# A change to a kernel

A Trainium2 kernel in Tile. Each change is traced through the code before it is run; then its result is given, and at the end why.

## The inputs

From the reference program:

~~~python
D_MODEL = 1024
BATCH = 1
SEQ = 256
DEPTH = 1
PLE_DIM = 256
N_DIFF_HEADS = 8
DIFF_HEAD_DIM = 64
DIFF_V_DIM = 2 * DIFF_HEAD_DIM
N_RET_HEADS = 4
RET_KEY_DIM = 128
RET_VAL_DIM = 2 * RET_KEY_DIM
D_FF = 4 * D_MODEL
Q_BLOCK = 128
RET_CHUNK = 128
EPS = 1e-6
DIFF_QK_W = N_DIFF_HEADS * 2 * DIFF_HEAD_DIM
DIFF_V_W = N_DIFF_HEADS * DIFF_V_DIM
RET_QK_W = N_RET_HEADS * RET_KEY_DIM
RET_V_W = N_RET_HEADS * RET_VAL_DIM
IN_SPLITS = (DIFF_QK_W, DIFF_QK_W, DIFF_V_W,
             RET_QK_W, RET_QK_W, RET_V_W, RET_V_W,
             D_MODEL, D_MODEL)
D_IN = sum(IN_SPLITS)
N_MIXERS = 2
MLSTM_HEADS = 4
MLSTM_DQK = D_MODEL // (2 * MLSTM_HEADS)
MLSTM_DV = D_MODEL // MLSTM_HEADS
MLSTM_QK = MLSTM_HEADS * MLSTM_DQK
MLSTM_V = MLSTM_HEADS * MLSTM_DV
MLSTM_IN = 2 * MLSTM_QK + 2 * MLSTM_V + 2 * MLSTM_HEADS
CHUNK = 64
SCONV_WIDTH = D_MODEL
CONV_K = 3
D_FF_2 = 2816
_drawn_inputs = setup_inputs
def setup_inputs(seed=0):
    out = dict(first_inputs(seed))
    for name, value in second_inputs(seed + 1).items():
        if name != "x":
            out[name + "_2"] = value
    return out
def setup_inputs(seed=0):
    import zlib
    import numpy as np
    out = dict(_drawn_inputs(seed))
    spreads = {}
    factors = {'lam_k1': 3.012,
     'lam_q2': 3.145,
     'g_diff_sub': 4.529,
     'g_ple': 29.309,
     'l0_mlstm_head_norm_2': 5.396,
     'l0_norm_ffn_2': 4.13,
     'l0_ffn_conv_b_2': 4.197,
     'final_norm_2': 8.725,
     'g_ret_sub': 6.646}
    for name, (base, spread) in spreads.items():
        noise = np.random.default_rng([zlib.crc32(name.encode()), seed]).standard_normal(out[name].shape)
        drawn = base * np.exp(spread * noise) if base else spread * noise
        out[name] = __import__('jax').numpy.asarray(drawn.astype(out[name].dtype))
    for name, factor in factors.items():
        out[name] = (out[name] * factor).astype(out[name].dtype)
    return out
~~~

## The kernel

This version passes the check below. Parts that the changes do not touch are left out, as marked.

~~~python
import math
from contextlib import ExitStack
import numpy as np
import concourse.bass as bass
import concourse.tile as tile
from concourse import mybir
from concourse._compat import with_exitstack
F32 = mybir.dt.float32
F32R = mybir.dt.float32r
ACTF = mybir.ActivationFunctionType
ALU = mybir.AluOpType
AXX = mybir.AxisListType.X
P = 128
T = 256
D = 1024
EPS = 1e-6
LAM_INIT = 0.8 - 0.6 * math.exp(-0.3 * 0)
LNEXP = "natural_log_exp_and_others"
NBUF = 6
NRAW = 4
NWARM = 9
NRAWUP = 2
JOINT = (("q0", "k0"), ("wo0", "wo1"), ("f1_0", "f1_1"), ("pg0", "pg1"), ("mq0", "mk0"), ("mw0", "mw1"), ("ug0", "uv0"))
NUP = 2816 // 256
NPAR = 65 + 176 + 2
PAD = 32
GAINS = [
# ... lines 28 to 30 left out
def _plan():
    slabs = []
    index = {}
    def slab(name, w, k0, nk, cl):
        index[name] = len(slabs)
        slabs.append((name, w, k0, nk, cl))
    for j in (0,):
        slab("q0", "w_in", 0, 8, 0)
        slab("k0", "w_in", 0, 8, 1024)
    for j in range(4):
# ... lines 41 to 82 left out
def _rows(slab):
    name, w, k0, nk, cl = slab
    return ((0, 1), (2, 3, 4), (5, 6, 7)) if name == "mv0" else (tuple(range(nk // 2)), tuple(range(nk // 2, nk)))
def _width(slab):
    return 264 if slab[0] == "mv0" else 2048 // slab[3]
def _place(name):
    n = name[0:2]
    if n == "dn" or name in ("va0", "va1", "vr2", "vr3", "gr1", "mv1", "mv2"):
        return 1, 1
    if n in ("va", "vr", "gr", "mv", "mo"):
        return 3, 3
    if n == "wp":
        return 0, 2
    return 3, 1
def _steps(ks, m):
    ks = list(ks)
    cuts = {(4, 0): (2, 2), (4, 1): (1, 3), (2, 0): (2,), (2, 1): (2,), (3, 0): (1, 2), (3, 1): (3,)}[len(ks), m]
    steps = []
    for n in cuts:
        steps += [(q, k) for q in range(3) for k in ks[:n]]
        ks = ks[n:]
    return steps
@with_exitstack
def block_kernel(ctx: ExitStack, tc: tile.TileContext, I, out):
    nc = tc.nc
    V, S, TE = nc.vector, nc.scalar, nc.tensor
    const = ctx.enter_context(tc.tile_pool(name="const", bufs=1))
    wpool = ctx.enter_context(tc.tile_pool(name="w", bufs=3))
    big = ctx.enter_context(tc.tile_pool(name="big", bufs=11))
    work = ctx.enter_context(tc.tile_pool(name="work", bufs=2))
    psum = ctx.enter_context(tc.tile_pool(name="psum", bufs=4, space=bass.MemoryType.PSUM))
    def bigt(name, dt=F32, cols=2048, place=0):
        return big.tile([P, 2112], dt, tag="big", name=name)[:, 16 * place:16 * place + cols]
    def c8(t):
        return t.rearrange("p (c t) -> p c t", t=T)
    def mmbank(name):
        return psum.tile([P, 512], F32, tag="mm", name=name)
    def aux(name):
        return psum.tile([P, 512], F32, tag="aux", name=name)
    def wk(name, cols, tag=None, bufs=2, parts=P):
        return work.tile([parts, cols], F32, tag=tag or name, name=name, bufs=bufs)
    def b2(ap):
        return ap.unsqueeze(1).to_broadcast([P, 2, T])
    def pr(ap):
        return ap.rearrange("p (c t) -> p c t", c=2)
    slabs, index, order = _plan()
    NS = len(slabs)
# ... lines 130 to 134 left out
    def geometry(i):
        return len(_rows(slabs[i])[0]), _width(slabs[i])
    def dma_to(n):
        while state["dma"] < min(n, len(order)):
            i, s = order[state["dma"]]
            name = slabs[i][0]
            kk, cw = len(_rows(slabs[i])[s]), _width(slabs[i])
            raw = wpool.tile([P, 1024], F32, tag="raw", name=f"raw_{name}_{s}", bufs=NRAW)
            v = raw[:, 0:kk * cw].rearrange("p (k n) -> p k n", k=kk)
            nc.sync.dma_start(out=raw[:, 0:kk * cw], in_=I["w"][state["dma"], :, 0:kk * cw])
            raw_t[i, s] = v
            state["dma"] += 1
    def slot_of(tag, i, s):
        name = slabs[i][0]
        kk, cw = len(_rows(slabs[i])[s]), _width(slabs[i])
        pitch = -(-cw // 64) * 64
        sh = 16 * _place(name)[tag == "lo"]
        t = wpool.tile([P, 1088], F32R, tag=tag, name=f"{tag}_{name}_{s}", bufs=NBUF)
        return t[:, sh:sh + kk * pitch].rearrange("p (k n) -> p k n", k=kk)[:, :, 0:cw]
    def high_to(n):
        while state["high"] < min(n, len(order)):
            i, s = order[state["high"]]
            dma_to(state["high"] + 1)
            hi_t[i, s] = slot_of("hi", i, s)
            S.activation(hi_t[i, s], raw_t[i, s], ACTF.Copy)
            state["high"] += 1
    def split_to(n):
        while state["split"] < min(n, len(order)):
            i, s = order[state["split"]]
            high_to(state["split"] + 1)
            raw = raw_t.pop((i, s))
            lo_t[i, s] = slot_of("lo", i, s)
            V.tensor_tensor(out=lo_t[i, s], in0=raw, in1=hi_t[i, s].bitcast(F32), op=ALU.subtract)
            state["split"] += 1
            dma_to(state["split"] + NRAW)
    def advance(gen):
        try:
            next(gen)
            return True
        except StopIteration:
            return False
    def slot():
        high_to(state["done"] + NBUF)
        pending[:] = [(i, g) for i, g in pending if advance(g)]
        split_to(state["done"] + NBUF)
        while state["done"] < len(order) and order[state["done"]] in used:
            state["done"] += 1
    STAT = 10 ** 6
    def drain(upto=None):
        while True:
            now = [(i, g) for i, g in pending if upto is None or i <= upto]
            if not now:
                return
            for e in now:
                if not advance(e[1]):
                    pending.remove(e)
    def later(i, f):
        def gen():
            r = f()
            if r is not None:
                yield from r
        pending.append((i, gen()))
    def need(i, s):
        split_to(order.index((i, s)) + 1)
    def pe_b(ps, i, xh, xl, ks, m, start, stop):
        kk = geometry(i)[0]
        o = ps[:, m * T:(m + 1) * T]
        sl = slice(m * P, (m + 1) * P)
        steps = _steps(ks, m)
        for n, (q, k) in enumerate(steps):
            wv = (lo_t if q == 2 else hi_t)[i, k // kk]
            TE.matmul(o, lhsT=wv[:, k % kk, sl], rhs=(xl if q == 1 else xh)[:, k, :], start=start and n == 0,
                      stop=stop and n == len(steps) - 1, skip_group_check=True)
    def pe_a(ps, i, xh, xl, ks, t, start, stop):
        o = ps[:, t * T:(t + 1) * T]
        ts = slice(t * P, (t + 1) * P)
        steps = _steps(ks, t)
        for n, (q, k) in enumerate(steps):
            wv = (lo_t if q == 2 else hi_t)[i, k // 4]
            TE.matmul(o, lhsT=(xl if q == 1 else xh)[:, k, ts], rhs=wv[:, k % 4, :], start=start and n == 0,
                      stop=stop and n == len(steps) - 1, skip_group_check=True)
    hooks_pe, hooks_post, hooks_mid = {}, {}, {}
    def at(name, pe=None, post=None, off=0, mid=False):
        i = index[name] + off
        if mid:
            hooks_mid.setdefault(i, []).append((pe, post))
            return
        if pe:
            hooks_pe.setdefault(i, []).append(pe)
        if post:
            hooks_post.setdefault(i, []).append(post)
    def after(i, *posts):
        if i in hooks_pe:
            drain(i - 1)
            for f in hooks_pe.pop(i):
                f()
        slot()
        for f in list(posts) + hooks_post.pop(i, []):
            later(i, f)
# ... lines 234 to 247 left out
    def step_b(name, xh, xl, post):
        i = index[name]
        ps = mmbank(f"ps_{name}")
        def piece(s):
            for m in range(2):
                pe_b(ps, i, xh, xl, range(4 * s, 4 * s + 4), m, s == 0 and m == 0, s == 1 and m == 1)
        halves(i, piece)
        after(i, lambda: post(ps))
    def step_a(name, xh, xl, post):
        i = index[name]
        ps = mmbank(f"ps_{name}")
        def piece(s):
            for t in range(2):
                pe_a(ps, i, xh, xl, range(4 * s, 4 * s + 4), t, s == 0 and t == 0, s == 1 and t == 1)
        halves(i, piece)
        after(i, lambda: post(ps))
    def step_wide(name, xh, xl):
        i = index[name]
        cw = _width(slabs[i])
        pss = [mmbank(f"ps_{name}_0"), aux(f"ps_{name}_1")]
        def piece(s):
            for t in range(2):
                ts = slice(t * P, (t + 1) * P)
                ks = _rows(slabs[i])[s]
                for q, k in _steps(ks, t):
                    TE.matmul(pss[t][:, 0:cw], lhsT=(xl if q == 1 else xh)[:, k, ts],
                              rhs=(lo_t if q == 2 else hi_t)[i, s][:, k - ks[0], :], start=k == 0 and q == 0,
                              stop=k == 7 and q == 2, skip_group_check=True)
        halves(i, piece)
        after(i)
        return pss
    def joint(names, xh, xl, stat_pe, stat_post, posts, early=None, wait=1):
        idx = [index[n] for n in names]
        pss = [mmbank(f"ps_{n}") for n in names]
        def stat():
            drain()
            stat_pe()
            stat_post()
        def tail():
            if early is None:
                stat()
            for i, ps, post in zip(idx, pss, posts):
                later(i, lambda ps=ps, post=post: post(ps))
            for i in idx:
                for f in hooks_post.pop(i, []):
                    later(i, f)
# ... lines 294 to 297 left out
                    pe_b(ps, i, xh, xl, ks, m, ks[0] == 0 and m == 0, ks[0] == 6 and m == 1)
                if ks[0] != 4:
                    used.add((i, ks[0] // 4))
                if i == idx[1] and ks[0] == early:
                    stat()
                if ks[0] != 6 or i == idx[0]:
                    slot()
        for i in idx:
            if i in hooks_pe:
                for f in hooks_pe.pop(i):
                    f()
        if wait:
            slot()
            tails.append((idx[1] + wait, tail))
        else:
            slot()
            tail()
    with tc.manual_schedule():
        S.preload_act_table_set(LNEXP)
        x = bigt("x0")
        xT = c8(x)
        par = const.tile([P, NPAR + PAD], F32, name="par")[:, 0:NPAR]
        nc.scalar.dma_start(out=par[:, 0:8], in_=I["par"][:, 0:8])
        first = [wpool.tile([P, 1024], F32, tag="raw", name=f"raw_{n}", bufs=NRAW) for n in range(4)]
        for c in range(4):
            nc.sync.dma_start(out=x[:, c * 512:(c + 1) * 512], in_=I["x_cols"][:, c * 512:(c + 1) * 512])
            for n in (c // 2 * 2, c // 2 * 2 + 1):
                cs = slice(c % 2 * 512, c % 2 * 512 + 512)
                nc.sync.dma_start(out=first[n][:, cs], in_=I["w"][n, :, cs])
        nc.sync.dma_start(out=par[:, 8:NPAR], in_=I["par"][:, 8:NPAR])
        state["dma"] = 4
        dma_to(5)
        ones = const.tile([P, P], F32, name="ones")
        V.memset(ones, 1.0 / D)
        epst = const.tile([P, 1], F32, name="epst")
        V.memset(epst, EPS)
        warm = aux("warm")
        for _ in range(NWARM):
            TE.matmul(warm[:, 0:P], lhsT=ones, rhs=ones, start=True, stop=True)
        ident = const.tile([P, P], F32, name="ident")
        nc.gpsimd.dma_start(out=ident, in_=I["c_ident"])
        lamt = wk("lamt", 768, tag="lg")[:, 0:T].rearrange("p (j d) -> p j d", j=4)
        cD = bigt("cD")
        maskT = const.tile([P, 384], F32, name="maskT")
        def newton(v, y0, w, name, out_t=None, parts=P, eps=EPS):
            t = wk(f"nt_{name}", w, tag=f"nt{w}", parts=parts, bufs=1)
            V.tensor_tensor(out=t, in0=y0, in1=y0, op=ALU.mult)
            V.scalar_tensor_tensor(out=t, in0=v, scalar=eps, in1=t, op0=ALU.add, op1=ALU.mult)
            V.tensor_scalar(out=t, in0=t, scalar1=-0.5, scalar2=1.5, op0=ALU.mult, op1=ALU.add)
            r = out_t if out_t is not None else wk(f"nr_{name}", w, tag=f"nr{w}", parts=parts, bufs=1 if w == T else 2)
            V.tensor_tensor(out=r, in0=t, in1=y0, op=ALU.mult)
            return r
        def rs_act(v, w, name, parts=P):
            y0 = wk(f"y0_{name}", w, tag=f"y0{w}", parts=parts)
            S.activation(y0, v, ACTF.Ln, bias=epst[0:parts, :])
            S.activation(y0, y0, ACTF.Exp, scale=-0.5)
            return y0
        hh, hl = bigt("hh", F32R), bigt("hl", F32R)
        hhv, hlv = c8(hh), c8(hl)
        goff = _offsets()
        def gcol(n, c=0):
            return par[:, goff[n] + c:goff[n] + c + 1]
        sqt = {}
        def sq_new(key):
            sqt[key] = wk(f"sqa_{key}", 512, tag="sqb" if key == "n5" else "sqa", bufs=1)
        def sq_add(key, src, j, scale=None):
            dst = sqt[key] if j == 0 else wk(f"sq_{key}_{j}", 512, tag="sq512", bufs=2)
            if scale is None:
                S.activation(dst, src, ACTF.Square)
            else:
                for c in range(2):
                    S.activation(dst[:, c * T:(c + 1) * T], src[:, c, :], ACTF.Square, scale=scale(2 * j + c))
            if j:
                V.tensor_tensor(out=sqt[key], in0=sqt[key], in1=dst, op=ALU.add)
            if j == 3:
                s = wk(f"sqs_{key}", T, tag="ssb" if key == "n5" else "ssa", bufs=1)
                V.tensor_tensor(out=s, in0=sqt[key][:, 0:T], in1=sqt[key][:, T:512], op=ALU.add)
                sqt[key] = s
        def split_gain(src, hv, lv, j, g, cs=(0, 1)):
            for c in cs:
                S.activation(hv[:, 2 * j + c, :], src[:, c, :], ACTF.Copy, scale=g(2 * j + c))
            for c in cs:
                V.scalar_tensor_tensor(out=lv[:, 2 * j + c, :], in0=src[:, c, :], scalar=g(2 * j + c),
                                       in1=hv[:, 2 * j + c, :].bitcast(F32), op0=ALU.mult, op1=ALU.subtract)
        def split_plain(src, hv, lv):
            S.activation(hv, src, ACTF.Copy)
            yield
            V.tensor_tensor(out=lv, in0=src, in1=hv.bitcast(F32), op=ALU.subtract)
        r1 = wk("r1", T, bufs=1)
        r1q = wk("r1q", T, bufs=1)
        r1c = wk("r1c", 2, bufs=1)
        lam = wk("lam", 1, bufs=1)
        def x_split(j, cs=(0, 1)):
            split_gain(xT[:, 2 * j:2 * j + 2, :], hhv, hlv, j, lambda c: gcol("g_mix", c), cs)
        sq_new("n1")
        for n in range(4):
            for tag, d in (("hi", hi_t), ("lo", lo_t)):
                d[order[n]] = slot_of(tag, *order[n])
        def first_split(n, ks):
            rv, hv, lv = first[n].rearrange("p (k n) -> p k n", k=4)[:, ks, :], hi_t[order[n]][:, ks, :], lo_t[order[n]][:, ks, :]
            S.activation(hv, rv, ACTF.Copy)
            V.tensor_tensor(out=lv, in0=rv, in1=hv.bitcast(F32), op=ALU.subtract)
        for k in range(2):
            x_split(0, (k,))
            first_split(0, slice(k, k + 1))
        first_split(1, slice(0, 2))
        for c in range(1, 4):
            x_split(c)
            sq_add("n1", x[:, (c - 1) * 512:c * 512], c - 1)
            for n in (c // 2 * 2, c // 2 * 2 + 1):
                first_split(n, slice(c % 2 * 2, c % 2 * 2 + 2))
        sq_add("n1", x[:, 1536:2048], 3)
        state["high"] = state["split"] = 4
        split_to(6)
        store = {}
        def r1_pe():
            pv = aux("pv_n1")
            TE.matmul(pv[:, 0:T], lhsT=ones, rhs=sqt["n1"], start=True, stop=True)
            store["pv1"] = pv
        def r1_post():
            pv = store.pop("pv1")
            y0 = rs_act(pv[:, 0:T], T, "n1")
            newton(pv[:, 0:T], y0, T, "n1", r1)
            V.tensor_scalar(out=r1q, in0=r1, scalar1=0.125, scalar2=None, op0=ALU.mult)
        def col_pe(key, r):
            def f():
                pc = aux(f"pc_{key}")
                for t in range(2):
                    TE.transpose(pc[:, t * P:(t + 1) * P], r[:, t * P:(t + 1) * P], ident)
                store[key] = pc
            return f
        def col_post(key, rc):
            def f():
                pc = store.pop(key)
                V.tensor_copy(rc, pc[:, 0:T].rearrange("p (t n) -> p t n", n=P)[:, :, 0])
            return f
        qt, kt = {}, {}
        def post_q(j):
            def f(ps):
                qt[j] = wk(f"qt{j}", 512, tag="qt", bufs=2)
                V.tensor_tensor(out=pr(qt[j]), in0=pr(ps), in1=b2(r1q), op=ALU.mult)
            return f
        def post_k(j):
            def f(ps):
                kt[j] = wk(f"kt{j}", 512, tag="kt", bufs=3)
                V.tensor_tensor(out=pr(kt[j]), in0=pr(ps), in1=b2(r1), op=ALU.mult)
            return f
        def post_tok(dst, j, rc):
            def f(ps):
                for t in range(2):
                    S.activation(dst[:, t, j * T:(j + 1) * T], ps[:, t * T:(t + 1) * T], ACTF.Copy, scale=rc[:, t:t + 1])
            return f
        def post_tok_split(dh, dl, j, rc, o):
            def f(ps):
                for t in range(2):
                    S.activation(dh[:, t, o:o + T], ps[:, t * T:(t + 1) * T], ACTF.Copy, scale=rc[:, t:t + 1])
                yield
                for t in range(2):
                    V.scalar_tensor_tensor(out=dl[:, t, o:o + T], in0=ps[:, t * T:(t + 1) * T], scalar=rc[:, t:t + 1],
                                           in1=dh[:, t, o:o + T].bitcast(F32), op0=ALU.mult, op1=ALU.subtract)
            return f
        def weighed(ps, w, name):
            s_ = wk(f"w_{name}", 384, tag="a")
            V.tensor_tensor(out=s_, in0=ps[:, 0:384], in1=w, op=ALU.mult)
            sp = work.tile([P, 768], F32R, tag="lg", name=f"ws_{name}", bufs=2)
            sh, sl = sp[:, 0:384], sp[:, 384:768]
            S.activation(sh, s_, ACTF.Copy)
            V.tensor_tensor(out=sl, in0=s_, in1=sh.bitcast(F32), op=ALU.subtract)
            return sh, sl
        def mix(o, sp, blocks):
            for q, (c, vh, vl) in enumerate(blocks):
                h_, l_ = sp[0][:, c:c + P], sp[1][:, c:c + P]
                TE.matmul(o, lhsT=h_, rhs=vh, start=q == 0, stop=False)
                TE.matmul(o, lhsT=l_, rhs=vh, start=False, stop=False)
                TE.matmul(o, lhsT=h_, rhs=vl, start=False, stop=q == len(blocks) - 1)
        def post_scaled(dst, j, r):
            def f(ps):
                V.tensor_tensor(out=dst[:, 2 * j:2 * j + 2, :], in0=pr(ps), in1=b2(r), op=ALU.mult)
            return f
        def lam_calc():
            pl = wk("pl", T, tag="nt256", bufs=1)[:, 0:64]
            sl_ = wk("sl", 2, bufs=1)
            for j in range(2):
                V.tensor_tensor(out=pl, in0=lamt[:, 2 * j, :], in1=lamt[:, 2 * j + 1, :], op=ALU.mult)
                V.tensor_reduce(out=sl_[:, j:j + 1], in_=pl, op=ALU.add, axis=AXX)
            S.activation(sl_, sl_, ACTF.Exp)
            V.tensor_tensor(out=lam, in0=sl_[:, 0:1], in1=sl_[:, 1:2], op=ALU.subtract)
            V.tensor_scalar(out=lam, in0=lam, scalar1=LAM_INIT, scalar2=None, op0=ALU.add)
            gd = wk("gd", 1, bufs=1)
            V.tensor_scalar(out=gd, in0=gcol("g_diff_sub"), scalar1=1.0 - LAM_INIT, scalar2=None, op0=ALU.mult)
            store["gd"] = gd
        va = bigt("va").rearrange("p (t n) -> p t n", t=2)
        yah, yal = bigt("yah", F32R), bigt("yal", F32R)
        yahv, yalv = c8(yah), c8(yal)
        def attention(h, base):
            st = {}
            slope = 2.0 ** (-8.0 * (h + 1) / 8)
            def s0_pe():
                q, k = qt[h // 2], kt[h // 2]
                c0 = (h % 2) * T
                st["sc"] = [aux(f"sc{h}_{c}") for c in range(2)]
                for o, n, qo in ((0, T, P), (T, P, 0)):
                    for c in range(2):
                        r = slice(64 * c, 64 * c + 64)
                        TE.matmul(st["sc"][c][:, o:o + n], lhsT=q[r, c0 + qo:c0 + qo + P], rhs=k[r, c0:c0 + n],
                                  start=True, stop=True)
            def s0_post():
                lg = wk(f"lg{h}", 768, tag="lg", bufs=2).rearrange("p (c n) -> p c n", c=2)
                for c in range(2):
                    V.scalar_tensor_tensor(out=lg[:, c, :], in0=cD[:, 0:384], scalar=slope, in1=st["sc"][c][:, 0:384],
                                           op0=ALU.mult, op1=ALU.add)
                nm = wk(f"nm{h}", 4, tag="nm")
                V.tensor_reduce(out=nm[:, 0:2], in_=lg[:, :, 0:T], op=ALU.max, axis=AXX, negate=True)
                V.tensor_reduce(out=nm[:, 2:4], in_=lg[:, :, T:384], op=ALU.max, axis=AXX, negate=True)
                del st["sc"]
                yield
                sm = wk(f"sm{h}", 4, tag="sm")
                for b, sl in ((0, slice(0, T)), (2, slice(T, 384))):
                    for c in range(2):
                        S.activation(lg[:, c, sl], lg[:, c, sl], ACTF.Exp, bias=nm[:, b + c:b + c + 1],
                                     accum_out=sm[:, b + c:b + c + 1])
                st["lg"], st["sm"] = lg, sm
            def s0b_post():
                lg, sm = st.pop("lg"), st.pop("sm")
                V.reciprocal(out=sm, in_=sm)
                V.tensor_scalar(out=sm[:, 1:4:2], in0=sm[:, 1:4:2], scalar1=lam, scalar2=None, op0=ALU.mult)
                a = wk(f"a{h}", 384, tag="a")
                for b, sl in ((0, slice(0, T)), (2, slice(T, 384))):
                    V.tensor_scalar(out=lg[:, 1, sl], in0=lg[:, 1, sl], scalar1=sm[:, b + 1:b + 2], scalar2=None, op0=ALU.mult)
                    V.scalar_tensor_tensor(out=a[:, sl], in0=lg[:, 0, sl], scalar=sm[:, b:b + 1], in1=lg[:, 1, sl],
                                           op0=ALU.mult, op1=ALU.subtract)
                st["a"] = a
            def s1_pe():
                a = st.pop("a")
                pa = aux(f"pa{h}")
                TE.transpose(pa[:, 0:P], a[:, T:384], ident)
                TE.transpose(pa[:, P:T], a[:, 0:P], ident)
                TE.transpose(pa[:, T:384], a[:, P:T], ident)
                st["pa"] = pa
            def s1_post():
                at_ = wk(f"aT{h}", 384, tag="aT")
                S.copy(at_, st.pop("pa")[:, 0:384])
                st["aT"] = at_
            def s2_pe():
                at_ = st.pop("aT")
                py = aux(f"py{h}")
                hs = slice(h * P, (h + 1) * P)
                TE.matmul(py[:, 0:P], lhsT=at_[:, 0:P], rhs=va[:, 0, hs], start=True, stop=True)
                TE.matmul(py[:, P:T], lhsT=at_[:, P:T], rhs=va[:, 0, hs], start=True, stop=False)
                TE.matmul(py[:, P:T], lhsT=at_[:, T:384], rhs=va[:, 1, hs], start=False, stop=True)
                st["py"] = py
            def s2_post():
                py = st.pop("py")
                y = wk(f"ya{h}", T, tag="ya")
                S.copy(y, py[:, 0:T])
                ss = wk(f"ass{h}", 2, tag="ss2")
                jk = wk(f"ysq{h}", T, tag="ysq")
                for t in range(2):
                    ts = slice(t * P, (t + 1) * P)
                    S.activation(jk[:, ts], py[:, ts], ACTF.Square, scale=P ** -0.5, accum_out=ss[:, t:t + 1])
                y0 = rs_act(ss, 2, f"a{h}")
                yield
                rs = newton(ss, y0, 2, f"a{h}")
                for t in range(2):
                    ts = slice(t * P, (t + 1) * P)
                    V.tensor_scalar(out=y[:, ts], in0=y[:, ts], scalar1=rs[:, t:t + 1], scalar2=None, op0=ALU.mult)
                st["y"] = y
            def s3_pe():
                y = st.pop("y")
                pt = aux(f"pyt{h}")
                for t in range(2):
                    ts = slice(t * P, (t + 1) * P)
                    TE.transpose(pt[:, ts], y[:, ts], ident)
                st["pt"] = pt
            def s3_post():
                pt = st.pop("pt")
                S.activation(yahv[:, h, :], pt[:, 0:T], ACTF.Copy, scale=store["gd"])
                yield
                V.scalar_tensor_tensor(out=yalv[:, h, :], in0=pt[:, 0:T], scalar=store["gd"],
                                       in1=yahv[:, h, :].bitcast(F32), op0=ALU.mult, op1=ALU.subtract)
            at("q0", s0_pe, s0_post, base)
            at("q0", None, s0b_post, base + 1)
            at("q0", s1_pe, s1_post, base + 2)
            at("q0", s2_pe, s2_post, base + 3)
            at("q0", s3_pe, s3_post, base + 5)
        for h, base in enumerate((3, 5, 8, 10, 12, 14, 16, 17)):
            attention(h, base)
        def retention(h, base):
            st = {}
            def r0_pe():
                ps = aux(f"rs{h}")
                TE.matmul(ps[:, 0:T], lhsT=krt[:, h, 0:P], rhs=qrt[:, h, :], start=True, stop=True)
                TE.matmul(ps[:, T:384], lhsT=krt[:, h, P:T], rhs=qrt[:, h, P:T], start=True, stop=True)
                st["ps"] = ps
            def r0_post():
                st["s"] = weighed(st.pop("ps"), cD[:, 384 * (h + 1):384 * (h + 2)], f"r{h}")
            def r1_pe_():
                s_ = st.pop("s")
                py = aux(f"ry{h}")
                hs = slice(h * T, (h + 1) * T)
                mix(py[:, 0:T], s_, [(0, vrh[:, 0, hs], vrl[:, 0, hs])])
                mix(py[:, T:512], s_, [(P, vrh[:, 0, hs], vrl[:, 0, hs]), (T, vrh[:, 1, hs], vrl[:, 1, hs])])
                st["py"] = py
            def r1_post_():
                py = pr(st.pop("py"))
                ss = wk(f"rss{h}", 2, tag="ss2")
                jk = wk(f"rsq{h}", T, tag="ysq")
                S.copy(yn[:, :, h * T:(h + 1) * T], py)
                for t in range(2):
                    S.activation(jk, py[:, t, :], ACTF.Square, scale=T ** -0.5, accum_out=ss[:, t:t + 1])
                y0 = rs_act(ss, 2, f"r{h}")
                yield
                newton(ss, y0, 2, f"r{h}", rsr[:, 2 * h:2 * h + 2])
            at("q0", r0_pe, r0_post, base)
            at("q0", r1_pe_, r1_post_, base + 1)
        for h, base in enumerate((18, 20, 21, 22)):
            retention(h, base)
        at("va1", None, lam_calc)
        i, ps0 = index["q0"], [mmbank(f"ps_{n}") for n in ("q0", "k0")]
        for c in range(4):
            for j in range(2):
                for m in range(2):
                    pe_b(ps0[j], i + j, hhv, hlv, range(2 * c, 2 * c + 2), m, c == 0 and m == 0, c == 3 and m == 1)
                if c % 2:
                    used.add((i + j, c // 2))
                    slot()
        def r1_tail():
            drain()
            r1_pe()
            r1_post()
            for j, post in enumerate((post_q(0), post_k(0))):
                later(i, lambda j=j, post=post: post(ps0[j]))
        tails.append((i + 2, r1_tail))
        nc.sync.dma_start(out=cD[:, 0:384], in_=I["c_mask"][:, 0:384])
        nc.gpsimd.dma_start(out=lamt, in_=I["lam"].rearrange("p (j d) -> p j d", j=4))
        step_a("va0", hhv, hlv, lambda ps: store.update(va0=ps))
        def r1c_tail():
            col_pe("c1", r1)()
            later(i, col_post("c1", r1c))
            later(i, lambda: post_tok(va, 0, r1c)(store.pop("va0")))
        tails.append((i + 3, r1c_tail))
        for j in range(1, 4):
            step_a(f"va{j}", hhv, hlv, post_tok(va, j, r1c))
        nc.sync.dma_start(out=cD[:, 384:1920], in_=I["c_mask"][:, 384:1920])
        nc.sync.dma_start(out=maskT, in_=I["c_mask"][:, 1920:2304])
        for j in range(1, 4):
            step_b(f"q{j}", hhv, hlv, post_q(j))
            step_b(f"k{j}", hhv, hlv, post_k(j))
        qk = bigt("qkr")
        qrt, krt = c8(qk)[:, 0:4, :], c8(qk)[:, 4:8, :]
        for j in range(2):
            step_b(f"qr{j}", hhv, hlv, post_scaled(qrt, j, r1))
        for j in range(2):
            step_b(f"kr{j}", hhv, hlv, post_scaled(krt, j, r1))
        vrh, vrl = (bigt(n, F32R).rearrange("p (t n) -> p t n", t=2) for n in ("vrh", "vrl"))
        yn = bigt("yn").rearrange("p (t n) -> p t n", t=2)
        rsr = wk("rsr", 8, bufs=1)
        for j in range(4):
            step_a(f"vr{j}", hhv, hlv, post_tok_split(vrh, vrl, j, r1c, j * T))
        gr, ga = bigt("gr").rearrange("p (t n) -> p t n", t=2), c8(bigt("ga"))
        def silu_gr():
            for t in range(2):
                S.activation(gr[:, t, :], gr[:, t, :], ACTF.Silu)
        def gate_tok(y, j, c, gate):
            hs = slice(j * T, (j + 1) * T)
            for t in range(2):
                V.scalar_tensor_tensor(out=y[:, t, hs], in0=y[:, t, hs], scalar=c[:, 2 * j + t:2 * j + t + 1],
                                       in1=gate[:, t, hs], op0=ALU.mult, op1=ALU.mult)
        def turn_pe(y, j, key):
            pt = aux(f"tu_{key}{j}")
            for d in range(2):
                for t in range(2):
                    TE.transpose(pt[:, d * T + t * P:d * T + (t + 1) * P], y[:, t, j * T + d * P:j * T + (d + 1) * P], ident)
            store[f"tu_{key}{j}"] = pr(pt)
        def turn_post(hv, lv, j, key, g):
            split_gain(store.pop(f"tu_{key}{j}"), hv, lv, j, lambda c: gcol(g, c))
        def yr_alloc():
            store["yrh"], store["yrl"] = c8(bigt("yrh", F32R)), c8(bigt("yrl", F32R))
        def sig(dst, js):
            def f():
                for j in js:
                    S.activation(dst[:, 2 * j:2 * j + 2, :], dst[:, 2 * j:2 * j + 2, :], ACTF.Sigmoid)
            return f
        at("ga2", None, silu_gr)
        at("ga3", None, yr_alloc)
        for j, n in enumerate(("ga2", "ga3", "gb0", "gb1")):
            at(n, None, lambda j=j: gate_tok(yn, j, rsr, gr))
        for j, n in enumerate(("ga3", "gb0", "gb1", "gb2")):
            at(n, lambda j=j: turn_pe(yn, j, "r"),
               lambda j=j: turn_post(store["yrh"], store["yrl"], j, "r", "g_ret_sub"))
        at("gb1", None, sig(ga, range(4)))
        for j in range(4):
            step_a(f"gr{j}", hhv, hlv, post_tok(gr, j, r1c))
        for j in range(4):
            step_b(f"ga{j}", hhv, hlv, post_scaled(ga, j, r1))
        gb = c8(bigt("gb"))
        at("gb2", None, sig(gb, range(3)))
        at("gb3", None, sig(gb, range(3, 4)))
        at("gb3", None, lambda: S.preload_act_table_set(LNEXP) and None)
        for j in range(4):
            step_b(f"gb{j}", hhv, hlv, post_scaled(gb, j, r1))
        yrhv, yrlv = store["yrh"], store["yrl"]
        mh, ml = bigt("mh", F32R), bigt("ml", F32R)
        mhv, mlv = c8(mh), c8(ml)
        mx = {}
        def post_wd(j):
            def f(ps):
                mx[j] = wk(f"mx{j}", 768, tag="lg")[:, 0:512]
                V.tensor_tensor(out=pr(mx[j]), in0=pr(ps), in1=ga[:, 2 * j:2 * j + 2, :], op=ALU.mult)
            return f
        def post_wr(j):
            def f(ps):
                t = gb[:, 2 * j:2 * j + 2, :]
                V.tensor_tensor(out=t, in0=pr(ps), in1=t, op=ALU.mult)
                m = pr(mx.pop(j))
                V.tensor_tensor(out=m, in0=m, in1=t, op=ALU.add)
                yield
                yield from split_plain(m, mhv[:, 2 * j:2 * j + 2, :], mlv[:, 2 * j:2 * j + 2, :])
            return f
        drain()
        for j in range(4):
            step_b(f"wd{j}", yahv, yalv, post_wd(j))
            step_b(f"wr{j}", yrhv, yrlv, post_wr(j))
        h2h, h2l = c8(bigt("h2h", F32R)), c8(bigt("h2l", F32R))
        def nop():
            return None
        def post_res(key, j, hv, lv, g, r=None):
            def f(ps):
                xp = xT[:, 2 * j:2 * j + 2, :]
                if r is None:
                    V.tensor_tensor(out=xp, in0=pr(ps), in1=xp, op=ALU.add)
                else:
                    t = wk(f"pr_{key}{j}", 768, tag="lg")[:, 0:512]
                    V.tensor_tensor(out=pr(t), in0=pr(ps), in1=b2(r), op=ALU.mult)
                    V.tensor_tensor(out=xp, in0=xp, in1=pr(t), op=ALU.add)
                yield
                split_gain(xp, hv, lv, j, lambda c: gcol(g, c))
                later(STAT, lambda: sq_add(key, xp, j))
            return f
        sq_new("n2")
        drain(STAT - 1)
        joint(["wo0", "wo1"], mhv, mlv, nop, nop, [post_res("n2", j, h2h, h2l, "g_mlp") for j in (0, 1)])
        for j in (2, 3):
            step_b(f"wo{j}", mhv, mlv, post_res("n2", j, h2h, h2l, "g_mlp"))
        r2 = wk("r2", T, tag="r1", bufs=1)
        def r2_pe_():
            pv = aux("pv_n2")
            TE.matmul(pv[:, 0:T], lhsT=ones, rhs=sqt["n2"], start=True, stop=True)
            store["pv2"] = pv
        def r2_post_():
            pv = store.pop("pv2")
            y0 = wk("y0_n2", T, tag="y0256")
            S.activation(y0, pv[:, 0:T], ACTF.Ln, bias=epst)
            S.activation(y0, y0, ACTF.Exp, scale=-1.0)
            V.scalar_tensor_tensor(out=r2, in0=pv[:, 0:T], scalar=EPS, in1=y0, op0=ALU.add, op1=ALU.mult)
            V.tensor_scalar(out=r2, in0=r2, scalar1=-1.0, scalar2=2.0, op0=ALU.mult, op1=ALU.add)
            V.tensor_tensor(out=r2, in0=r2, in1=y0, op=ALU.mult)
        ah, al = {}, {}
        def post_f1(j):
            def f(ps):
                if j % 4 == 0:
                    ah[j // 4], al[j // 4] = c8(bigt(f"ah{j}", F32R)), c8(bigt(f"al{j}", F32R))
                r = wk(f"rl{j}", 512, tag="sq512", bufs=2)
                a = wk(f"ra{j}", 768, tag="lg")[:, 0:512]
                S.activation(r, ps, ACTF.Relu)
                yield
                V.scalar_tensor_tensor(out=a, in0=ps, scalar=0.0, in1=r, op0=ALU.max, op1=ALU.mult)
                yield
                jj = j % 4
                yield from split_plain(pr(a), ah[j // 4][:, 2 * jj:2 * jj + 2, :], al[j // 4][:, 2 * jj:2 * jj + 2, :])
            return f
        drain(STAT - 1)
        joint(["f1_0", "f1_1"], h2h, h2l, r2_pe_, r2_post_, [post_f1(0), post_f1(1)])
        for j in range(2, 16):
            step_b(f"f1_{j}", h2h, h2l, post_f1(j))
        pn = wk("pn", 512, tag="qt")
        nc.sync.dma_start(out=pn, in_=I["p_cols"])
        pTh, pTl = (pr(work.tile([P, 512], F32R, tag="kt", name=n, bufs=3)) for n in ("pTh", "pTl"))
        at("f2_0_1", None, lambda: split_plain(pr(pn), pTh, pTl))
        h3h, h3l = c8(bigt("h3h", F32R)), c8(bigt("h3l", F32R))
        sq_new("n3")
        drain()
        for j in range(4):
            ps = mmbank(f"ps_f2_{j}")
            for kg in range(4):
                i = index[f"f2_{j}_{kg}"]
                def piece(s):
                    for m in range(2):
                        pe_b(ps, i, ah[kg], al[kg], range(4 * s, 4 * s + 4), m, kg == 0 and s == 0 and m == 0,
                             kg == 3 and s == 1 and m == 1)
                halves(i, piece)
                after(i, *([lambda j=j, ps=ps: post_res("n3", j, h3h, h3l, "g_ple", r2)(ps)] if kg == 3 else []))
        pw = c8(bigt("pw"))
        r3 = wk("r3", T, tag="r1q", bufs=1)
        i = index["wp"]
        need(i, 0)
        need(i, 1)
        for j in range(4):
            ps = mmbank(f"ps_wp{j}")
            for m in range(2):
                o = ps[:, m * T:(m + 1) * T]
                sl = slice((2 * j + m) * P, (2 * j + m + 1) * P)
                for k in range(2):
                    hv, lv = hi_t[i, k], lo_t[i, k]
                    TE.matmul(o, lhsT=hv[:, 0, sl], rhs=pTh[:, k, :], start=k == 0, stop=False)
                    TE.matmul(o, lhsT=hv[:, 0, sl], rhs=pTl[:, k, :], start=False, stop=False)
                    TE.matmul(o, lhsT=lv[:, 0, sl], rhs=pTh[:, k, :], start=False, stop=k == 1)
            later(i, lambda j=j, ps=ps: S.copy(pw[:, 2 * j:2 * j + 2, :], pr(ps)) and None)
            if j == 1:
                slot()
        used |= {(i, 0), (i, 1)}
        drain()
        slot()
        def r3_pe():
            pv = aux("pv_n3")
            TE.matmul(pv[:, 0:T], lhsT=ones, rhs=sqt["n3"], start=True, stop=True)
            store["pv3"] = pv
        def r3_post():
            pv = store.pop("pv3")
            y0 = rs_act(pv[:, 0:T], T, "n3")
            newton(pv[:, 0:T], y0, T, "n3", r3)
# ... lines 819 to 840 left out
        def squares(xp, j):
            for _ in range((2, 2, 1, 0)[j]):
                yield
            while store.get("squared", 0) < j:
                yield
            store["squared"] = j + 1
            sq_add("n4", xp, j)
            sq_add("n5", xp, j, scale=lambda c: gcol("g_final", c))
# ... lines 849 to 856 left out
        def r4_pe():
            pv = aux("pv_n4")
            TE.matmul(pv[:, 0:T], lhsT=ones, rhs=sqt["n4"], start=True, stop=True)
            TE.matmul(pv[:, T:512], lhsT=ones, rhs=sqt["n5"], start=True, stop=True)
            store["pv4"] = pv
# ... lines 862 to 874 left out
        def r4_late():
            m4 = store.pop("m4")
            y0 = rs_act(m4, T, "n4")
            yield
            newton(m4, y0, T, "n4", r4)
# ... lines 880 to 883 left out
        def gates0(pss):
            for t in range(2):
                for q in range(2):
                    S.activation(gtokv[:, t, 32 * q:32 * q + 4], pss[t][:, T + 4 * q:T + 4 * q + 4], ACTF.Copy, scale=rrc[:, t:t + 1])
        def gates1_pe():
            pg = aux("pg_t")
            for t in range(2):
                TE.transpose(pg[0:64, t * P:(t + 1) * P], gtokv[:, t, :], ident)
            gt["pg"] = pg
# ... lines 893 to 904 left out
        def gates2():
# ... lines 906 to 917 left out
            mp = work.tile([P, 512], F32R, tag="qt", name="mp", bufs=2)[0:4, :]
# ... lines 919 to 921 left out
        def gates3_pe():
            pa = aux("pa_g")
            for t in range(2):
                for q, src in enumerate((gt["a"], gt["me"][:, T:512])):
                    TE.transpose(pa[:, 8 * q + 4 * t:8 * q + 4 * t + 4], src[:, t * P:(t + 1) * P], ident[0:4, 0:4])
            gt["pa"] = pa
        def gates3_post():
            ac = wk("acol", 16, bufs=1)
            V.tensor_copy(ac, gt.pop("pa")[:, 0:16])
            gt["ac"] = ac
        dm = bigt("dm").rearrange("p (h n) -> p h n", h=4)
        pick = const.tile([P, 512], F32R, name="pick")[0:4, :]
        S.activation(pick.rearrange("p (h n) -> p h n", h=4), ident[0:4, 0:4].unsqueeze(2).to_broadcast([4, 4, P]), ACTF.Copy)
        def decay_pe(j):
            pm = aux(f"mm{j}")
            for c in range(2):
                h = 2 * j + c
                sel = pick[:, h * P:(h + 1) * P]
                TE.matmul(pm[:, c * T:(c + 1) * T], lhsT=sel, rhs=gt["mp"][:, 0:T], start=True, stop=False)
                TE.matmul(pm[:, c * T:(c + 1) * T], lhsT=sel, rhs=gt["mp"][:, T:512], start=False, stop=True)
            gt[f"pm{j}"] = pm
        def decay_post(j):
            pm, ac = gt.pop(f"pm{j}"), gt["ac"]
            for c in range(2):
                h = 2 * j + c
                for o, n, q, a in ((0, T, 0, ac[:, h:h + 1]), (T, P, P, ac[:, 4 + h:5 + h])):
                    V.scalar_tensor_tensor(out=dm[:, h, o:o + n], in0=pm[:, c * T + q:c * T + q + n], scalar=a,
                                           in1=maskT[:, o:o + n], op0=ALU.subtract, op1=ALU.max)
            yield
            d = dm[:, 2 * j:2 * j + 2, 0:384]
            S.activation(d, d, ACTF.Exp, scale=-1.0)
# ... lines 953 to 961 left out
        def mlstm(h, n0, n1):
            st = {}
            va_, dc = ((0, T), (2, 0))[h % 2]
            def h0_pe():
                ps = aux(f"ms{h}")
                TE.matmul(ps[:, 0:T], lhsT=mkt[:, h, 0:P], rhs=mqt[:, h, :], start=True, stop=True)
                TE.matmul(ps[:, T:384], lhsT=mkt[:, h, P:T], rhs=mqt[:, h, P:T], start=True, stop=True)
                st["ps"] = ps
            def h0_post():
                if h < 2:
                    yield
                st["d"] = weighed(st.pop("ps"), dm[:, h, 0:384], f"m{h}")
            def h1_pe():
                d = st.pop("d")
                vs = slice(514 * (h // 2) + T * (h % 2), 514 * (h // 2) + T * (h % 2) + 258)
                py = [(mmbank if h == 1 else aux)(f"my{h}_{t}") for t in range(2)]
                mix(py[0][:, 0:258], d, [(0, mvh[:, 0, vs], mvl[:, 0, vs])])
                mix(py[1][:, 0:258], d, [(P, mvh[:, 0, vs], mvl[:, 0, vs]), (T, mvh[:, 1, vs], mvl[:, 1, vs])])
                st["py"] = py
            def h1_post():
# ... lines 982 to 998 left out
                yield
                rs = newton(v, y0, 2, f"m{h}")
                V.tensor_tensor(out=mc[:, 2 * h:2 * h + 2], in0=q, in1=rs, op=ALU.mult)
            at(n0, h0_pe, h0_post)
            at(n1, h1_pe, h1_post)
        def xnorm():
            for c in range(8):
                V.scalar_tensor_tensor(out=xT[:, c, :], in0=xT[:, c, :], scalar=gcol("g_final", c), in1=r4,
                                       op0=ALU.mult, op1=ALU.mult)
        def mv0_tail(pss):
            col_pe("c5", rr)()
            i = index["mq1"]
            later(i, col_post("c5", rrc))
            later(i, lambda: gates0(pss))
            later(i, lambda: post_halves(mvh, mvl, rrc, [pss[t][:, 0:T] for t in range(2)]))
        def post_halves(dh, dl, rc, pts):
            for t in range(2):
                S.activation(dh[:, t, 0:T], pts[t], ACTF.Copy, scale=rc[:, t:t + 1])
            yield
            for t in range(2):
                V.scalar_tensor_tensor(out=dl[:, t, 0:T], in0=pts[t], scalar=rc[:, t:t + 1], in1=dh[:, t, 0:T].bitcast(F32),
                                       op0=ALU.mult, op1=ALU.subtract)
# ... lines 1021 to 1023 left out
        at("mo0", None, r4_late)
        for j, n in enumerate(("mv2", "mv2")):
            at(n, lambda j=j: decay_pe(j), lambda j=j: decay_post(j))
        mlstm(2, "mv3", "mo0")
# ... lines 1028 to 1041 left out
        def post_mo(j):
            def f(ps):
                for t in range(2):
                    S.activation(og[:, t, j * T:(j + 1) * T], ps[:, t * T:(t + 1) * T], ACTF.Copy if j < 2 else ACTF.Sigmoid,
                                 scale=rrc[:, t:t + 1])
                if j == 3:
                    S.preload_act_table_set(LNEXP)
            return f
        def og01():
            for t in range(2):
                S.activation(og[:, t, 0:512], og[:, t, 0:512], ACTF.Sigmoid)
# ... lines 1053 to 1067 left out
        def r6_pe():
            pv = aux("pv_n6")
            TE.matmul(pv[:, 0:T], lhsT=ones, rhs=sqt["n6"], start=True, stop=True)
            store["pv6"] = pv
        cvt = par[:, goff["conv"]:goff["conv"] + 176]
        def r6_post():
            pv = store.pop("pv6")
            y0 = rs_act(pv[:, 0:T], T, "n6")
            newton(pv[:, 0:T], y0, T, "n6", r6)
            for j in range(4):
                later(0, lambda j=j: h7_split(j))
        gh, gl = {}, {}
        h7h, h7l = c8(bigt("h7h", F32R)), c8(bigt("h7l", F32R))
        def h7_split(j):
            for _ in range(j):
                yield
            s2 = slice(2 * j, 2 * j + 2)
            t = pr(wk(f"h7_{j}", 768, tag="lg")[:, 0:512])
            for c in range(2):
                V.scalar_tensor_tensor(out=t[:, c, :], in0=xT[:, 2 * j + c, :], scalar=gcol("l0_norm_ffn_2", 2 * j + c), in1=r6,
                                       op0=ALU.mult, op1=ALU.mult)
            yield
            yield from split_plain(t, h7h[:, s2, :], h7l[:, s2, :])
# ... lines 1091 to 1110 left out
        def post_ug(j):
            def f(ps):
                yield from conv(ps, 2 * j, 2 * j, f"g{j}")
                y = ug[j] = pr(ring[:, (2 * j) % 4, :])
                S.activation(y, y, ACTF.Silu)
                if j == NUP - 1:
                    S.preload_act_table_set(LNEXP)
            return f
        def post_uv(j):
            def f(ps):
                yield from conv(ps, 22 + 2 * j, 2 * j + 1, f"v{j}")
                y = pr(ring[:, (2 * j + 1) % 4, :])
                V.tensor_tensor(out=y, in0=ug.pop(j), in1=y, op=ALU.mult)
                yield
                b, r = divmod(2 * j, 8)
                if r == 0:
                    gh[b], gl[b] = c8(bigt(f"gh{b}", F32R)), c8(bigt(f"gl{b}", F32R, place=2))
                yield from split_plain(y, gh[b][:, r:r + 2, :], gl[b][:, r:r + 2, :])
            return f
        xtok = bigt("xtok").rearrange("p (t d) -> p t d", t=2)
        def xtok_pe(t, n):
            def f():
                pt = aux(f"xt{t}{n}")
                for c in range(4):
                    TE.transpose(pt[:, c * P:(c + 1) * P], xT[:, 4 * n + c, t * P:(t + 1) * P], ident)
                store[f"xt{t}{n}"] = pt
            return f
        def xtok_post(t, n):
            def f():
                S.copy(xtok[:, t, n * 512:(n + 1) * 512], store.pop(f"xt{t}{n}"))
            return f
# ... lines 1142 to 1145 left out
        for j in range(1, NUP):
            if j == NRAWUP:
                drain(0)
            hv, lv = (h6h, h6l) if j < NRAWUP else (h7h, h7l)
            step_b(f"ug{j}", hv, lv, post_ug(j))
            step_b(f"uv{j}", hv, lv, post_uv(j))
        gfb = bigt("gfb")[:, 0:D]
        nc.gpsimd.dma_start(out=gfb, in_=I["final_norm_2"].partition_broadcast(P))
        cuts = {0: ((0, 512), (512, 1024)), 1: ((0, 512), (512, 768), (768, 1024))}
        acc = {(t, c): (mmbank if c[0] == 768 else aux)(f"acc{t}_{c[0]}") for t in range(2) for c in cuts[t]}
        NK = 22
        LATE = 4
        def pe_down(parts, t, c, f, turn):
            ts = slice(t * P, (t + 1) * P)
            o = acc[t, c][:, f - c[0]:f - c[0] + T]
            steps = [((q + turn) % 3, p) for q in range(3) for p in parts]
            for n, (q, (i, s)) in enumerate(steps):
                k = 2 * (i - index["dn0"]) + s
                b, r = divmod(k, 8)
                TE.matmul(o, lhsT=(gl if q == 1 else gh)[b][:, r, ts], rhs=(lo_t if q == 2 else hi_t)[i, s][:, 0, f:f + T],
                          start=k == 0 and n == 0 and f == c[0], stop=k == NK - 1 and n == len(steps) - 1 and f + T == c[1],
                          skip_group_check=True)
# ... lines 1168 to 1184 left out
        def summed(t, q):
            c0, c1 = cuts[t][q]
            xs = xtok[:, t, c0:c1]
            V.tensor_tensor(out=xs, in0=acc[t, (c0, c1)][:, 0:c1 - c0], in1=xs, op=ALU.add)
            jk = wk(f"fj{t}{q}", 512, tag="sq512", bufs=2)
            S.activation(jk[:, 0:c1 - c0], xs, ACTF.Square, scale=1.0 / 32.0, accum_out=fs[:, 3 * t + q:3 * t + q + 1])
        def total(t, q):
            f = fs[:, 3 * t + q:3 * t + q + 1]
            V.scalar_tensor_tensor(out=f, in0=fs[:, 3 * t + q - 1:3 * t + q], scalar=EPS if q == 1 else 0.0, in1=f,
                                   op0=ALU.add, op1=ALU.add)
            return f
        def gained(t, n):
            xs = xtok[:, t, n * 512:(n + 1) * 512]
            V.tensor_tensor(out=xs, in0=xs, in1=gfb[:, n * 512:(n + 1) * 512], op=ALU.mult)
        def rough(v, t):
            y0 = wk(f"fy{t}", 1)
            S.activation(y0, v, ACTF.Ln)
            S.activation(y0, y0, ACTF.Exp, scale=-0.5)
            return y0
        def refined(v, y0, t):
            r = wk(f"fr{t}", 1)
            V.tensor_scalar(out=r, in0=y0, scalar1=y0, scalar2=v, op0=ALU.mult, op1=ALU.mult)
            V.tensor_scalar(out=r, in0=r, scalar1=-0.5, scalar2=1.5, op0=ALU.mult, op1=ALU.add)
            V.tensor_tensor(out=r, in0=r, in1=y0, op=ALU.mult)
            return r
        def scaled_act(t, n, r):
            ns = slice(n * 512, (n + 1) * 512)
            S.activation(xtok[:, t, ns], xtok[:, t, ns], ACTF.Copy, scale=r)
            nc.sync.dma_start(out=out[0, t * P:(t + 1) * P, ns], in_=xtok[:, t, ns])
        def scaled_dve(t, n, r):
            ns = slice(n * 512, (n + 1) * 512)
            V.tensor_scalar(out=xtok[:, t, ns], in0=xtok[:, t, ns], scalar1=r, scalar2=None, op0=ALU.mult)
            nc.sync.dma_start(out=out[0, t * P:(t + 1) * P, ns], in_=xtok[:, t, ns])
# ... lines 1218 to 1252 left out
def _offsets():
    off, o = {}, 0
    for n, r in GAINS + [("conv", 176), ("gates", 2)]:
        off[n] = o
        o += r
    assert o == NPAR
    return off
def _columns(a):
    return np.asarray(a).reshape(-1, P).T
def _packed(inputs):
# ... lines 1263 to 1269 left out
    slabs, _, order = _plan()
    w = np.zeros((len(order), P, 1024), np.float32)
    for h, (i, s) in enumerate(order):
        name, key, k0, nk, cl = slabs[i]
        ks, cw = _rows(slabs[i])[s], _width(slabs[i])
        kk = len(ks)
        m = f[key][0] if f[key].ndim == 3 else f[key]
        rows = m[(k0 + ks[0]) * P:(k0 + ks[0] + kk) * P]
        cols = rows[:, cl:cl + cw] if name != "mv0" else np.concatenate([rows[:, cl:cl + T], rows[:, 3072:3080]], axis=1)
        w[h, :, 0:kk * cw] = cols.reshape(kk, P, cw).transpose(1, 0, 2).reshape(P, kk * cw)
    return {
# ... lines 1281 to 1287 left out
def kernel(**inputs):
# ... lines 1289 to 1292 left out
    for name, a in (_packed(inputs) | _constants()).items():
        a = np.ascontiguousarray(a)
        arrays[f"in_{name}_dram"] = a
        args[name] = nc.dram_tensor(f"in_{name}_dram", a.shape, mybir.dt.from_np(a.dtype), kind="ExternalInput").ap()
    out = nc.dram_tensor("out_0_dram", (1, T, D), F32, kind="ExternalOutput").ap()
# ... lines 1298 to 1302 left out
~~~

## The check

Each version is built for the chip and then run in the instruction-level simulator with its race detector on. The run must end, and the outputs must be finite and agree with the reference within bounds. A version can fail by a data race, a semaphore race, a deadlock, NaN or inf, wrong values, a read of memory that it has not written, or a refusal by the build. The simulator fills memory that was never written with NaN and refuses most reads of bytes that still belong to an earlier tile. Tile gives a tile its slot at its first write; tiles of one tag take their slots in the order in which the code first writes them, while other ready work may be reordered; a deadlock over slots is found when the kernel is built.

## Change 1, to the kernel above

~~~diff
--- before.py
+++ after.py
@@ -495,7 +495,7 @@
             def s0_pe():
                 q, k = qt[h // 2], kt[h // 2]
                 c0 = (h % 2) * T
-                st["sc"] = [aux(f"sc{h}_{c}") for c in range(2)]
+                st["sc"] = [(aux if h in (1, 3) else mmbank)(f"sc{h}_{c}") for c in range(2)]
                 for o, n, qo in ((0, T, P), (T, P, 0)):
                     for c in range(2):
                         r = slice(64 * c, 64 * c + 64)
@@ -578,14 +578,14 @@
             at("q0", s0_pe, s0_post, base)
             at("q0", None, s0b_post, base + 1)
             at("q0", s1_pe, s1_post, base + 2)
-            at("q0", s2_pe, s2_post, base + 3)
-            at("q0", s3_pe, s3_post, base + 5)
-        for h, base in enumerate((3, 5, 8, 10, 12, 14, 16, 17)):
+            at("q0", s2_pe, s2_post, base + 4)
+            at("q0", s3_pe, s3_post, base + 6)
+        for h, base in enumerate((4, 4, 8, 8, 10, 12, 14, 16)):
             attention(h, base)
         def retention(h, base):
             st = {}
             def r0_pe():
-                ps = aux(f"rs{h}")
+                ps = mmbank(f"rs{h}")
                 TE.matmul(ps[:, 0:T], lhsT=krt[:, h, 0:P], rhs=qrt[:, h, :], start=True, stop=True)
                 TE.matmul(ps[:, T:384], lhsT=krt[:, h, P:T], rhs=qrt[:, h, P:T], start=True, stop=True)
                 st["ps"] = ps
@@ -609,8 +609,8 @@
                 yield
                 newton(ss, y0, 2, f"r{h}", rsr[:, 2 * h:2 * h + 2])
             at("q0", r0_pe, r0_post, base)
-            at("q0", r1_pe_, r1_post_, base + 1)
-        for h, base in enumerate((18, 20, 21, 22)):
+            at("q0", r1_pe_, r1_post_, base + 2)
+        for h, base in enumerate((20, 20, 22, 22)):
             retention(h, base)
         at("va1", None, lam_calc)
         i, ps0 = index["q0"], [mmbank(f"ps_{n}") for n in ("q0", "k0")]
~~~

### Trace

1. The diff, in order.
 - Hunk 1: `st["sc"]` of heads 0, 2, 4, 5, 6, 7 moves from PSUM tag "aux" to "mm". Heads 1 and 3 stay on "aux". Each tag has 4 banks.
 - Hunk 2: `s2` moves from base+3 to base+4 and `s3` from base+5 to base+6. The bases become 4, 4, 8, 8, 10, 12, 14, 16.
 - Hunk 2, end: retention `ps` moves from "aux" to "mm".
 - Hunk 3: `r1_pe_`/`r1_post_` move to base+2, with bases 20, 20, 22, 22.
 - Touched through timing: tags "lg", "a", "aT", "nm", "sm", "ya", "ysq", "ss2", "qt", "kt", and the first writes of "big" tiles.

2. Step numbers. `_plan` is partly left out. The printed start (q0, k0, then a loop of four) and the step calls give q0 0, k0 1, va0-3 2-5, q1 6, k1 7, q2 8, k2 9, q3 10, k3 11, qr 12-13, kr 14-15, vr 16-19, gr 20-23, ga 24-27, gb 28-31. `after(i)` does `drain(i - 1)`, runs all PE hooks, calls `slot()`, then queues the posts. Every post numbered below i is therefore emitted before the PE hooks of i.

3. Do heads start after their operands? Heads 0 and 1 at 4 read `qt[0]`, `kt[0]`. `r1_tail` queues those posts with number 0, and its threshold is 2. The tail runner in `halves` is left out, but head 0 previously read the same tiles at 3. Heads 2 and 3 at 8 need q1 and k1 (6, 7). Heads 4 and 5 at 10 and 12 need q2 and k2 (8, 9), and `drain(9)` emits the latter. Heads 6 and 7 at 14 and 16 need 10 and 11. All exist.

4. Is a "qt" or "kt" slot wanted while a reader is still ahead? `qt2` is first written by the post of 8 and takes `qt0`'s slot, whose last reader is at 4. `qt3`, in the post of 10, takes `qt1`'s, read by the hooks of 8. `kt3`, in the post of 11, takes `kt0`'s. No writer waits on a later reader.

5. "aux" count per hook batch, earlier ones having been read after the drain.
 - 4: sc1 takes 2.
 - 6: pa0, pa1 take 2.
 - 8: py0, py1 and sc3 (two) take 4.
 - 10: pyt0, pyt1, pa2, pa3 take 4.
 - 12: py2, py3, pa4 take 3.
 - 14: pyt2, pyt3, py4, pa5 take 4.
 - 16: pyt4, py5, pa6 take 3.
 - 18: pyt5, py6, pa7 take 3.
 - 20: pyt6, py7 take 2.
 - 22: pyt7, ry0, ry1 take 3.
 - 24: ry2, ry3 take 2.
 The maximum is 4, exactly the tag's `bufs=4`. Had heads 1 and 3 shared the "mm" tag instead, that one would have held five.

6. "mm" count. At 8: `ps_q2` plus two sc2 banks is 3, with `ps_k1` already read through `drain(7)`. Step 9 writes `ps_k2` into the fourth. Before step 10 writes `ps_q3`, is anything free? `after(9)` calls `slot()`, which advances each pending generator of 8. `post_q(2)` reads `ps_q2`, and `s0_post` reads both sc banks before its first `yield`. Three banks are free even if the omitted `halves` made no `slot()` call. Steps 4, 10, 12, 14, 16 follow the same count. At 20, `ps_gr0`, rs0, rs1 make 3, gr1 takes the fourth, and `weighed` reads rs on its first advance. At 22 it repeats. No cycle.

7. "lg", two slots. `lamt` holds one until `lam_calc`, queued at va1 (3). Does `lg1` then stall behind it? `drain(3)` emits `lam_calc` before the hooks of 4, so lg0 and lg1 get both. Their last reads are in `s0b_post` of 5, and lg2, lg3 come in the posts of 8. lg2 and lg3 end at 9, then come lg4 at 10, lg5 at 12, lg6 at 14, lg7 at 16. ws_r0 and ws_r1 are written at 20 and read by `r1_pe_` at 22; ws_r2 and ws_r3 are written in the posts of 22, after those hooks. Read again at 24. Closed.

8. Could `s0b_post` pop `st["lg"]` too early? `s0_post` has one yield, and `s0b_post` is queued behind it one step later. `pending` advances in list order, and `s0_post` had an advance in `after(base+1)`'s `slot()` already. It finishes first.

9. Other two-slot tags.
 - "a": heads 0 and 1 write at 5, read at 6; 2 and 3 at 9, read at 10; then one head at a time.
 - "aT": heads 0 and 1 at 6, read at 8; 2 and 3 at 10, read by the hooks of 12, before `s1_post` of head 4 there.
 - "ya": heads 0 and 1 at 8, read at 10; 2 and 3 at 12, read at 14, before head 4's post of 14.
 - "ss2" and "y02": two interleaved heads fill both slots on the first pass, and `newton` reads them on the second. "nt2" has one buffer, yet each `newton` call consumes it whole.
 - Retention pairs at 22 and 24 meet no attention `s2`, the last of which is at 20.

10. "big", 11 slots. Before gr: x0, cD, hh, hl, va, yah, yal, qkr, vrh, vrl, ten tiles. yn's first write moves from the post of 19 to 22, so gr (post of 20) now comes first and takes the eleventh slot or va's. Is va free for yn at 22? Its last read is `s2_pe` of head 7 at 16+4 = 20, in the hooks. ga at 24 needs another: `krt`/`qrt` are last read by `r0_pe` at 22, and cD by `weighed` in the posts of 22. yrh and yrl at 27 and gb at 28 need three: cD's or qkr's, plus vrh and vrl, released by `r1_pe_` at 24. Live tiles stay at 11 or below.

11. Do retention results arrive before use? `krt` ends at 15 and `vrh` at 19, before 20 and 22. Heads 2 and 3 write yn and `rsr` in the posts of 24; `gate_tok` for j=2 runs at gb0 (28), after `drain(26)` at ga3. `yahv[7]` is written in the posts of 22, and `drain()` precedes wd0. The `lam` and `gd` writes precede step 5.

12. Bank sharing and legality. In `s0_pe`, c=0 and c=1 use different row groups, but `st["sc"][c]` are separate tiles, hence separate banks, on either tag. Per the Trainium skill's PSUM page, `start=True` clears bits over its own bank only; the projection accumulating in "mm" sits in another bank and is already finished in `after`. Both tags are [P, 512] F32, so 8 banks in total is unchanged. The TensorE writes and VectorE reads stay legal.

13. Weighing. No step found a fault. The riskiest points are the four "aux" tiles at 8, 10 and 14, closed by `drain(i - 1)`, and the first write of `yn` after gr, closed by head 7's `s2_pe` at 20. The arithmetic is unchanged. The residual doubt is the omitted `halves` and `_plan`. The forecast is a pass.

Verdict before the run: it passes the check (chance of passing: 91 in 100).

### Result

The version passed the check. It also gave the right result on a Trainium2 chip.

## Why change 1 passed

A near version deadlocked:

~~~text
DeadlockException: Deadlock detected!
Tile raw_ga3_1_2211 (needed by I-2212, InstDMACopy from kernel.py::144) is waiting for a slot of tag 'raw' of pool 'w' (bufs=4); all of that tag's slots are held by raw_ga1_1_2007, raw_ga2_0_2046, raw_ga2_1_2079, raw_ga3_0_2142.
Tile rss1_2191 (needed by I-2194, InstActivation from kernel.py::607) is waiting for a slot of tag 'ss2' of pool 'work' (bufs=2); all of that tag's slots are held by ass7_2176, rss0_2183.
If the tiles on a line above must be live at the same time, raise bufs= for their tag or give some of them another tag.
  line 1298, in kernel: with tile.TileContext(nc) as tc:
~~~

From that version to this one:

~~~diff
--- before.py
+++ after.py
@@ -496,5 +496,5 @@
                 q, k = qt[h // 2], kt[h // 2]
                 c0 = (h % 2) * T
-                st["sc"] = [mmbank(f"sc{h}_{c}") for c in range(2)]
+                st["sc"] = [(aux if h in (1, 3) else mmbank)(f"sc{h}_{c}") for c in range(2)]
                 for o, n, qo in ((0, T, P), (T, P, 0)):
                     for c in range(2):
@@ -581,6 +581,6 @@
             at("q0", s2_pe, s2_post, base + 4)
             at("q0", s3_pe, s3_post, base + 6)
-        for h in range(8):
-            attention(h, 4 + 2 * h)
+        for h, base in enumerate((4, 4, 8, 8, 10, 12, 14, 16)):
+            attention(h, base)
         def retention(h, base):
             st = {}
~~~

The tightest place is tag "ss2" with its default two slots. `s2_post` and `r1_post_` each write an `ss` tile, then `yield`, and only the next advance lets `newton` consume it. `pending[:] = [... if advance(g)]` and `drain` advance each queued generator once per pass. In code order, a third such generator queued at the same step therefore writes its tile before `newton` reads either earlier one.

By the printed part of the plan, head 7 at base 16 runs `s2_post` at 20, and retention heads 0 and 1 run `r1_post_` at 20+2 = 22. The hooks at 22 start with `drain(i - 1)`, which finishes head 7's `newton` first. The writers per step are two at 8, two at 12, one each at 14, 16, 18 and 20, two at 22 and two at 24.

The near version's `attention(h, 4 + 2 * h)` puts head 7 at 18, so its `s2_post` lands at 22 beside both retention posts. The message names exactly these: `rss1_2191` waits while `ass7_2176` and `rss0_2183` hold "ss2". The base tuple `(4, 4, 8, 8, 10, 12, 14, 16)` prevents that. The 'raw' line is likely the weight stream backing up behind this stall. The slot limit comes from the code and the message. Moving the scores of heads 1 and 3 to `aux` answers a separate need: with the new pairs, "mm" would hold five banks against four (not run).

The trace in hindsight. The forecast was right. Step 9 decided it: two interleaved heads fill "ss2", and "Retention pairs at 22 and 24 meet no attention `s2`, the last of which is at 20". The near version breaks exactly that. Step 13 ranked the "aux" counts and `yn` as riskiest. The recounts of "aux" (2, 2, 4, 4, 3, 4, 3, 3, 2, 3, 2), "mm", "lg" and "big" agree with the printed code. Step 2 rested on the partly omitted `_plan`, and steps 3 and 6 touched the omitted `halves`. The pass settles that those lines cause no build deadlock; the separately reported chip run gave the right result.

To carry over. When hooks are moved between steps, count for each tag the generators that write a tile before a `yield` and read it after, across every kind of hook at that step (here attention and retention), and compare the count with `bufs`.
